# A change to a kernel

A Trainium2 kernel in Tile for eight cores. Each change is traced through the code before it is run; then its result is given, and at the end why.

## The inputs

From the reference program:

~~~python
D_MODEL = 2048
BATCH = 1
SEQ = 256
DEPTH = 2
N_MIXERS = 2
N_A = (DEPTH + 1) // 2
N_B = DEPTH // 2
CHUNK = 128
A_WIDTH = D_MODEL
A_GROUPS = 16
A_GROUP_DIM = A_WIDTH // A_GROUPS
B_HEADS = 16
B_HEAD_DIM = D_MODEL // B_HEADS
Q_BLOCK = 128
FFN_HIDDEN = ((-(-8 * D_MODEL // 3) + 255) // 256) * 256
N_MOD = 6
EPS = 1e-6
kernel_name = "hybrid_sgu_fox_adaln_trunk"
_drawn_inputs = setup_float32
def setup_float32(seed: int = 0) -> dict:
    key = jax.random.key(0)
    ks = jax.random.split(key, 24)
    D, F_H, AW = D_MODEL, FFN_HIDDEN, A_WIDTH
    nrm = lambda k, shape, s: jax.random.normal(k, shape, jnp.float32) * s
    x = nrm(ks[0], (BATCH, SEQ, D), 1.0)
    c = nrm(ks[1], (BATCH, D), 1.0)
    ada_w = nrm(ks[2], (DEPTH, D, N_MOD * D), 0.5 * D ** -0.5)
    ada_b = nrm(ks[3], (DEPTH, N_MOD * D), 0.02)
    norm_mix_g = 1.0 + nrm(ks[4], (DEPTH, D), 0.02)
    norm_ffn_g = 1.0 + nrm(ks[5], (DEPTH, D), 0.02)
    a_w_in = nrm(ks[6], (N_A, D, 2 * AW), D ** -0.5)
    a_b_in = nrm(ks[7], (N_A, 2 * AW), 0.02)
    a_ln_g = 1.0 + nrm(ks[8], (N_A, AW), 0.02)
    a_ln_b = nrm(ks[9], (N_A, AW), 0.02)
    a_w_s = nrm(ks[10], (N_A, A_GROUPS, CHUNK, CHUNK), CHUNK ** -0.5)
    a_b_s = 1.0 + nrm(ks[11], (N_A, A_GROUPS, CHUNK), 0.02)
    a_w_out = nrm(ks[12], (N_A, AW, D), AW ** -0.5)
    b_w_qkv = nrm(ks[13], (N_B, D, 3 * D), D ** -0.5)
    b_w_f = nrm(ks[14], (N_B, D, B_HEADS), 0.5 * D ** -0.5)
    b_w_in = jnp.concatenate([b_w_qkv, b_w_f], axis=-1)
    b_b_f = jax.random.uniform(ks[15], (N_B, B_HEADS), jnp.float32, 1.0, 6.0)
    b_w_out = nrm(ks[16], (N_B, D, D), D ** -0.5)
    ffn_w_gate = nrm(ks[17], (DEPTH, D, F_H), D ** -0.5)
    ffn_w_up = nrm(ks[18], (DEPTH, D, F_H), D ** -0.5)
    ffn_w_down = nrm(ks[19], (DEPTH, F_H, D), F_H ** -0.5)
    final_g = 1.0 + nrm(ks[20], (D,), 0.02)
    return {"x": x, "c": c, "ada_w": ada_w, "ada_b": ada_b,
            "norm_mix_g": norm_mix_g, "norm_ffn_g": norm_ffn_g,
            "a_w_in": a_w_in, "a_b_in": a_b_in, "a_ln_g": a_ln_g, "a_ln_b": a_ln_b,
            "a_w_s": a_w_s, "a_b_s": a_b_s, "a_w_out": a_w_out,
            "b_w_in": b_w_in, "b_b_f": b_b_f, "b_w_out": b_w_out,
            "ffn_w_gate": ffn_w_gate, "ffn_w_up": ffn_w_up, "ffn_w_down": ffn_w_down,
            "final_g": final_g}
def setup_float32(seed=0):
    import zlib
    import numpy as np
    out = dict(_drawn_inputs(seed))
    spreads = {}
    factors = {'norm_mix_g': 8.0,
     'norm_ffn_g': 6.686,
     'a_b_in': 8.0,
     'a_ln_g': 8.0,
     'a_ln_b': 8.0,
     'a_b_s': 8.0,
     'final_g': 2.874}
    for name, (base, spread) in spreads.items():
        noise = np.random.default_rng([zlib.crc32(name.encode()), seed]).standard_normal(out[name].shape)
        drawn = base * np.exp(spread * noise) if base else spread * noise
        out[name] = __import__('jax').numpy.asarray(drawn.astype(out[name].dtype))
    for name, factor in factors.items():
        out[name] = (out[name] * factor).astype(out[name].dtype)
    return out
def setup_inputs():
    return {k: jnp.asarray(v).astype(jnp.bfloat16) for k, v in setup_float32(0).items()}
~~~

## The kernel

This version passes the check below. Parts that the changes do not touch are left out, as marked.

~~~python
import concourse.bass as bass
from concourse import mybir
BF = mybir.dt.bfloat16
F32 = mybir.dt.float32
ALU = mybir.AluOpType
AF = mybir.ActivationFunctionType
AX = mybir.AxisListType
GROUPS = [list(range(8))]
EIGHT = ("core_a", "core_b", "hbm")
D = 2048
HID = 704
EPS = 1e-6
NEG = -1e30
DEPTH = 4
FENCES = {'xm10': 85, 'r1': 88, 'xm11': 94, 'o0': 102, 'o1': 112, 'xf10': 113, 'xf11': 119}
SYNC = mybir.DependencyInfo(mybir.DependencyClass.Sync, mybir.DependencyReason.DATA)
def input_shard_spec():
    return {
        "x": (None, None, EIGHT),
        "norm_mix_g": (None, EIGHT),
        "norm_ffn_g": (None, EIGHT),
        "a_ln_g": (None, EIGHT),
# ... lines 23 to 32 left out
class Kern:
    def __init__(self, tc, ins, outs, pools):
        self.tc, self.nc, self.ins, self.out = tc, tc.nc, ins, outs[0]
        self.cp, self.wp, self.ap, self.pp = pools
        self.pid = self.nc.sync.partition_id()
        self.loads, self.plan, self.last, self.tiles, self.fence = [], [], {}, {}, None
    def ps(self, name, dt=F32):
        n = 512 if dt == F32 else 1024
        return self.pp.tile([128, n], dt, name=name, tag="ps")
    def add(self, key, tag, shape, pieces):
        for part, src in pieces:
            self.plan.append((key, tag, shape, part, src))
        self.last[key] = len(self.plan)
    def pump(self, n):
        while len(self.loads) < n:
            key, tag, shape, part, src = self.plan[len(self.loads)]
            if key not in self.tiles:
                self.tiles[key] = self.wp.tile(shape, BF, name=key, tag=tag)
            with self.nc.allow_non_contiguous_dma("two gate columns per core"):
                i = self.nc.sync.dma_start(out=part(self.tiles[key]), in_=src)
            if len(self.loads) >= DEPTH:
                self.tc.add_manual_dep(i.ins, self.loads[-DEPTH].ins.name, SYNC, reason="load window")
            if self.fence is not None:
                self.tc.add_manual_dep(i.ins, self.fence.ins.name, SYNC, reason="exchange first")
                self.fence = None
            self.loads.append(i)
    def get(self, key):
        self.pump(self.last[key])
        return self.tiles[key]
    def ahead(self, name, ready):
        if name in FENCES and FENCES[name] >= len(self.loads):
            self.pump(FENCES[name])
            self.fence = ready
    def plan_cols(self, key, src):
        q = lambda k: (lambda t: t[:, 4 * k : 4 * k + 4])
        self.add(key, "w8", [128, 16, 256], [(q(k), src[:, 4 * k : 4 * k + 4]) for k in range(4)])
    def plan_gu(self, l, between=lambda: None):
        g, u = (self.ins[n][l].rearrange("(k p) c -> p k c", p=128) for n in ("ffn_w_gate", "ffn_w_up"))
        self.plan_cols(f"gu{l}_a", g[:, :, 0:256])
        between()
        self.plan_cols(f"gu{l}_b", u[:, :, 0:256])
        pieces = []
        part = lambda k, a, b: (lambda t: t[:, k, a:b])
        for q in range(8):
            k = slice(2 * q, 2 * q + 2)
            pieces.append((part(k, 0, 448), g[:, k, 256:HID]))
            pieces.append((part(k, 512, 896), u[:, k, 256:640]))
            if q % 4 == 0:
                k = slice(2 * q, 2 * q + 8)
                pieces.append((part(k, 448, 512), u[:, k, 640:HID]))
        self.add(f"gu{l}_e", "gue", [128, 16, 896], pieces)
    def plan_down(self, l, rows):
        w = self.ins["ffn_w_down"][l]
        v = w.rearrange("(r h) c -> h r c", h=HID)[:, :, bass.ds(self.pid * 256, 256)]
        for j in (5, 0, 1, 2, 3, 4) if rows else (0, 1, 5, 2, 3, 4):
            n = 128 if j < 5 else 64
            part = lambda h, n=n: (lambda t: t[0:n, h])
            if rows:
                hs = (slice(0, D // 2), slice(D // 2, D))
                self.add(f"dn{l}_{j}", f"dn{j}", [128, D], [(part(h), w[bass.ds(self.pid * HID + 128 * j, n), h]) for h in hs])
            else:
                hs = (slice(0, 4), slice(4, 8))
                self.add(f"dn{l}_{j}", f"dn{j}", [128, 8, 256], [(part(h), v[128 * j : 128 * j + n, h]) for h in hs])
    def plan_loads(self):
        ins = self.ins
# ... lines 98 to 100 left out
        def ada(l, *ms):
            for m in ms:
                self.plan_cols(f"ada{l}_{m}", mine(rows(ins["ada_w"][l]), m * D))
# ... lines 104 to 109 left out
        self.plan_gu(0, lambda: ada(0, 3))
        self.plan_down(0, True)
        ada(0, 5)
        ada(1, 1, 0)
        for i, c in enumerate(("w_q", "w_k", "w_va")):
            self.plan_cols(c, mine(bw, i * D))
        ada(1, 2)
# ... lines 117 to 119 left out
        ada(1, 5)
        self.plan_down(1, False)
    def rsqrt(self, out, in_):
        self.nc.gpsimd.tensor_tensor(out=out, in0=in_, in1=self.neghalf[:, 0 : in_.shape[1]], op=ALU.pow)
    def setup(self):
        nc, ins, cp = self.nc, self.ins, self.cp
        self.vrow = cp.tile([21, 256], BF, name="vrow")
        self.crow = cp.tile([16, 128], BF, name="crow")
        self.xin = self.ap.tile([128, 2, 256], BF, name="xin", tag="u0")
        v = self.vrow
        self.scratch = cp.tile([128, 2], F32, name="scratch")
        nc.vector.memset(self.scratch[:], 0.0)
        self.table(AF.Gelu)
        nc.scalar.dma_start(out=self.crow[:], in_=ins["c"][0].rearrange("(k p) -> k p", p=128))
        pid = nc.gpsimd.partition_id()
        ab = ins["ada_b"].rearrange("l (m c) -> (l m) c", c=D)
        nc.gpsimd.dma_start(out=v[0:12, :], in_=ab[:, bass.ds(pid * 256, 256)])
        bi = ins["a_b_in"][0].rearrange("(m c) -> m c", c=D)
        nc.gpsimd.dma_start(out=v[12:14, :], in_=bi[:, bass.ds(pid * 256, 256)])
        nc.scalar.dma_start(out=self.xin[:], in_=ins["x"][0].rearrange("(n p) c -> p n c", p=128))
        nc.scalar.dma_start(out=v[14:16, :], in_=ins["norm_mix_g"][:, :])
# ... lines 141 to 144 left out
        th = cp.tile([16, 128], F32, name="cth")
        nc.scalar.activation(th[:], self.crow[:], AF.Tanh, scale=0.5)
        self.fgrow = cp.tile([1, 256], BF, name="fgrow")
        nc.scalar.dma_start(out=self.fgrow[:], in_=ins["final_g"].rearrange("(a c) -> a c", a=1))
        self.ws = cp.tile([128, 2, 128], BF, name="ws")
        nc.scalar.dma_start(out=self.ws[:], in_=ins["a_w_s"][0].rearrange("g t s -> t g s"))
        self.bsrow = cp.tile([1, 256], BF, name="bsrow")
        nc.scalar.dma_start(out=self.bsrow[:], in_=ins["a_b_s"].rearrange("a g t -> a (g t)"))
        self.lnbb = cp.tile([128, 256], BF, name="lnbb")
        nc.scalar.dma_start(out=self.lnbb[:], in_=ins["a_ln_b"][0].partition_broadcast(128))
        self.bf = cp.tile([128, 2], BF, name="bfb")
        nc.scalar.dma_start(out=self.bf[:], in_=ins["b_b_f"][0].partition_broadcast(128))
        self.wfl = cp.tile([128, 2, 16], BF, name="wfl")
        rows = ins["b_w_in"][0][bass.ds(pid * 256, 256), 3 * D : 3 * D + 16]
        with nc.allow_non_contiguous_dma("a few gate columns"):
            nc.gpsimd.dma_start(out=self.wfl[:], in_=rows.rearrange("(j p) c -> p j c", p=128))
        self.ident = cp.tile([128, 128], BF, name="ident")
        self.identf = cp.tile([128, 128], F32, name="identf")
        self.onesf = cp.tile([128, 128], F32, name="onesf")
        self.ones = cp.tile([128, 128], BF, name="ones")
        self.neghalf = cp.tile([128, 4], F32, name="neghalf")
        nc.vector.memset(self.onesf[:], 1.0)
        nc.vector.memset(self.ones[:], 1.0)
        nc.vector.memset(self.neghalf[:], -0.5)
        self.eps = cp.tile([128, 1], F32, name="eps")
        nc.vector.memset(self.eps[:], EPS)
        nc.gpsimd.affine_select(out=self.identf[:], in_=self.onesf[:], pattern=[[-1, 128]], compare_op=ALU.is_equal, fill=0.0, base=0, channel_multiplier=1)
        nc.vector.tensor_copy(self.ident[:], self.identf[:])
        self.upper = cp.tile([128, 256], BF, name="upper")
        nc.vector.memset(self.upper[:, 128:256], 1.0)
        nc.gpsimd.affine_select(out=self.upper[:, 0:128], in_=self.ones[:], pattern=[[1, 128]], compare_op=ALU.is_ge, fill=0.0, base=0, channel_multiplier=-1)
        self.tri = cp.tile([128, 128], F32, name="tri")
        nc.vector.memset(self.tri[:], 0.0)
        nc.gpsimd.affine_select(out=self.tri[:], in_=self.tri[:], pattern=[[-1, 128]], compare_op=ALU.is_ge, fill=NEG, base=0, channel_multiplier=1)
        nc.vector.tensor_scalar(out=th[:], in0=th[:], scalar1=0.5, scalar2=0.5, op0=ALU.mult, op1=ALU.add)
        cact = cp.tile([16, 128], BF, name="cact")
        nc.vector.tensor_tensor(out=cact[:], in0=th[:], in1=self.crow[:], op=ALU.mult)
        p = self.ps("cT", BF)
        nc.tensor.transpose(p[:, 0:16], cact[:], self.ident[0:16, 0:16])
        self.cT = cp.tile([128, 16], BF, name="cT_sb")
        nc.vector.tensor_copy(self.cT[:], p[:, 0:16])
        self.cTf = cp.tile([128, 16], F32, name="cTf")
        nc.vector.tensor_copy(self.cTf[:], p[:, 0:16])
        p = self.ps("vT", BF)
        self.vec = cp.tile([128, 2, 21], F32, name="vec")
        for h in range(2):
            nc.tensor.transpose(p[:, h * 32 : h * 32 + 21], v[:, h * 128 : (h + 1) * 128], self.ident[0:21, 0:21])
            nc.vector.tensor_copy(self.vec[:, h], p[:, h * 32 : h * 32 + 21])
        self.x = [cp.tile([128, 2, 128], F32, name=f"xres{n}") for n in range(2)]
        p = self.ps("xT", BF)
        for n in range(2):
            for j in range(2):
                nc.tensor.transpose(p[:, n * 256 + j * 128 : n * 256 + j * 128 + 128], self.xin[:, n, j * 128 : (j + 1) * 128], self.ident[:])
            nc.vector.tensor_copy(self.x[n][:], p[:, n * 256 : n * 256 + 256].rearrange("p (j t) -> p j t", j=2))
        self.mod = [[None] * 6 for _ in range(2)]
    def spatial_mask(self):
        self.nc.gpsimd.affine_select(out=self.ws[:], in_=self.ws[:], pattern=[[0, 2], [-1, 128]], compare_op=ALU.is_ge, fill=0.0, base=0, channel_multiplier=1)
    def spatial_transpose(self):
        nc = self.nc
        p = self.ps("wsT_ps", BF)
        self.wsT = self.cp.tile([128, 2, 128], BF, name="wsT")
        for g in range(2):
            nc.tensor.transpose(p[:, g * 128 : (g + 1) * 128], self.ws[:, g], self.ident[:])
        nc.scalar.copy(self.wsT[:], p[:, 0:256].rearrange("p (g t) -> p g t", g=2))
    def final_gain(self):
        p = self.ps("fgb_ps")
        self.fgb = self.cp.tile([128, 256], BF, name="fgb")
        self.nc.tensor.matmul(p[:, 0:256], lhsT=self.ones[0:1, :], rhs=self.fgrow[:], start=True, stop=True)
        self.nc.scalar.copy(self.fgb[:], p[:, 0:256])
    def spatial_bias(self):
        nc = self.nc
        self.sb = self.cp.tile([128, 2, 128], F32, name="sb")
        p = self.ps("sb_ps")
        for g in range(2):
            o = p[:, g * 128 : (g + 1) * 128]
            nc.tensor.matmul(o, lhsT=self.lnbb[:, g * 128 : (g + 1) * 128], rhs=self.wsT[:, g], start=True, stop=False)
            nc.tensor.matmul(o, lhsT=self.ones[0:1, :], rhs=self.bsrow[0:1, g * 128 : (g + 1) * 128], start=False, stop=True)
        nc.scalar.copy(self.sb[:], p[:, 0:256].rearrange("p (g t) -> p g t", g=2))
    def do_ada(self, l, m):
        nc = self.nc
        w = self.get(f"ada{l}_{m}")
        p = self.ps(f"ada{l}_{m}_ps")
        for h in range(2):
            for k in range(16):
                nc.tensor.matmul(p[:, h : h + 1], lhsT=w[:, k, h * 128 : (h + 1) * 128], rhs=self.cT[:, k : k + 1], start=(k == 0), stop=(k == 15))
        t = self.cp.tile([128, 2], F32, name=f"mod{l}_{m}")
        nc.vector.tensor_tensor(out=t[:], in0=p[:, 0:2], in1=self.vec[:, :, l * 6 + m], op=ALU.add)
        self.mod[l][m] = t
        return t
    def row_parts(self, key):
        nc = self.nc
        w = self.get(key)
        acc = self.ap.tile([128, 256], F32, name="rowacc", tag="u1")
        for k in range(16):
            c = self.cTf[:, k : k + 1]
            if k == 0:
                nc.vector.tensor_scalar(out=acc[:], in0=w[:, k], scalar1=c, scalar2=None, op0=ALU.mult)
            else:
                nc.vector.scalar_tensor_tensor(out=acc[:], in0=w[:, k], scalar=c, in1=acc[:], op0=ALU.mult, op1=ALU.add)
        part = self.ap.tile([128, 2, 256], BF, name="rowpart", tag="z", bufs=2)
        nc.vector.tensor_copy(part[:, 0], acc[:])
        nc.vector.tensor_tensor(out=part[:, 1], in0=acc[:], in1=part[:, 0], op=ALU.subtract)
        return part
    def row_spread(self, part, row, out):
        nc = self.nc
        p = self.ps("row")
        for i in range(2):
            nc.tensor.matmul(p[:, 0:256], lhsT=self.ones[:], rhs=part[:, i], start=(i == 0), stop=False)
        nc.tensor.matmul(p[:, 0:256], lhsT=self.ident[0:21, row : row + 1].to_broadcast([21, 128]), rhs=self.vrow[:], start=False, stop=True)
        nc.scalar.copy(out[:], p[:, 0:256])
    def amp(self, l, s):
        t = self.cp.tile([128, 2], F32, name=f"amp{l}_{s}")
        g = self.vec[:, :, 14 + 2 * s + l]
        self.nc.vector.scalar_tensor_tensor(out=t[:], in0=self.mod[l][3 * s + 1][:], scalar=1.0, in1=g, op0=ALU.add, op1=ALU.mult)
        return t
    def xg_tiles(self, tag, s=0):
        return [self.ap.tile([128, 8, 260 if n == s else 258], BF, name=f"xg{tag}{n}", tag=f"xg{n}", bufs=2) for n in range(2)]
    def send_x(self, cc, sem, tag, n, xg, amp, sh):
        nc = self.nc
        w = xg[n].shape[2] // 2 - 1
        pk = self.ap.tile([128, 2 * w + 2], BF, name=f"pk{tag}{n}", tag=f"pk{n}")
        sq = self.ap.tile([128, 2, 128], BF, name=f"sq{tag}{n}", tag="sq", bufs=2)
        xs = self.x[n]
        def half(j):
            nc.scalar.activation(sq[:, j], xs[:, j], AF.Square)
            nc.vector.tensor_scalar(out=pk[:, j * w : j * w + 128], in0=xs[:, j], scalar1=amp[:, j : j + 1], scalar2=None, op0=ALU.mult)
        def finish():
            if w == 129:
                for j in range(2):
                    nc.vector.tensor_copy(pk[:, j * 129 + 128 : j * 129 + 129], sh()[:, j : j + 1])
            p = self.ps(f"ss{tag}{n}")
            for j in range(2):
                nc.tensor.matmul(p[:, 0:1], lhsT=sq[:, j], rhs=self.ones[:, 0:1], start=(j == 0), stop=(j == 1))
            i = nc.vector.tensor_copy(pk[:, 2 * w : 2 * w + 2].bitcast(F32), p[:, 0:1])
            self.ahead(f"x{tag}{n}", i)
            cc.remote_dma_broadcast_einops(xg[n][:].bitcast(F32), pk[:].bitcast(F32), remote_sem=sem, repeat="R p f -> S p R f")
            cc.wait_inc(sem, 16, acquire=[xg[n][:]])
        return half, finish
    def rms_of(self, tag, n, xg):
        nc = self.nc
        ss = self.ap.tile([128, 1], F32, name=f"rs{tag}{n}", tag="rs", bufs=2)
        w = xg[n].shape[2] - 2
        nc.vector.tensor_reduce(out=ss[:], in_=xg[n][:, :, w : w + 2].bitcast(F32).rearrange("p r o -> p o r"), axis=AX.X, op=ALU.add)
        nc.vector.tensor_scalar(out=ss[:], in0=ss[:], scalar1=1.0 / D, scalar2=EPS, op0=ALU.mult, op1=ALU.add)
        rc = self.ap.tile([128, 1], F32, name=f"rc{tag}{n}", tag="rc", bufs=2)
        self.rsqrt(rc[:], ss[:])
        dg = self.ap.tile([128, 128], F32, name=f"rdg{tag}{n}", tag="rdg", bufs=2)
        nc.vector.tensor_scalar(out=dg[:], in0=self.identf[:], scalar1=rc[:], scalar2=None, op0=ALU.mult)
        return rc, dg
    def rms_spread(self, dg, rb, copy=None):
        p = self.ps(dg.name + "_ps")
        self.nc.tensor.matmul(p[:, 0:128], lhsT=self.onesf[:], rhs=dg[:], start=True, stop=True)
        (copy or self.nc.scalar.copy)(rb, p[:, 0:128])
    def mm(self, o, lhs, xg, n, kt, first=True, last=True):
        w = xg[n].shape[2] // 2 - 1
        r, j = divmod(kt, 2)
        self.nc.tensor.matmul(o[:, 0:w], lhsT=lhs, rhs=xg[n][:, r, j * w : j * w + w], start=(kt == 0 and first), stop=(kt == 15 and last))
    def proj2(self, name, w, xg, n, hooks=()):
        p = self.ps(name)
        for kt in range(16):
            if kt in hooks:
                hooks[kt]()
            for h in range(2):
                self.mm(p[:, h * 256 :], w[:, kt, h * 128 : (h + 1) * 128], xg, n, kt, h == 0, h == 1)
        return p
    @staticmethod
    def two(p):
        return p[:].rearrange("p (h t) -> p h t", h=2)[:, :, 0:128]
    def table(self, func):
        self.nc.scalar.activation(self.scratch[:, 1:2], self.scratch[:, 0:1], func)
    def warm(self, k):
        p = self.ps("warm")
        for i in range(k):
            self.nc.tensor.matmul(p[:, 0:256], lhsT=self.ones[:], rhs=self.lnbb[:], start=True, stop=True)
    @staticmethod
    def gu_lhs(gu, j, s):
        if j < 2:
            return lambda kt: gu("ab"[s])[:, kt, j * 128 : (j + 1) * 128]
        c = 384 if j == 5 else (j - 2) * 128 + 512 * s
        return lambda kt: gu("e")[:, kt, c : c + 128]
    def gu_chunk(self, l, acc, gu, xg, keys, n, hooks=()):
        for k in keys:
            if n == 0:
                acc[k] = self.ps(f"gu{l}_{k[0]}{k[1]}")
            lhs = self.gu_lhs(gu, *k)
            for kt in range(16):
                if kt in hooks:
                    hooks[kt]()
                self.mm(acc[k][:, 256 * n :], lhs(kt), xg, n, kt)
    def gu_tile(self, l, acc, gu, xg, keys, kts=range(16), ns=(0, 1)):
        for k in keys:
            if k not in acc:
                acc[k] = self.ps(f"gu{l}_{k[0]}{k[1]}")
        for kt in kts:
            for k in keys:
                lhs = self.gu_lhs(gu, *k)(kt)
                for n in ns:
                    self.mm(acc[k][:, 256 * n :], lhs, xg, n, kt, n == 0, n == 1)
    def hidden(self, l, j, acc, rb):
        nc = self.nc
        hid = self.ap.tile([128, 256], BF, name=f"hid{l}_{j}", tag=f"hid{j}")
        gt = self.ap.tile([128, 256], F32, name=f"gt{l}_{j}", tag="gt", bufs=2)
        ut = self.ap.tile([128, 256], F32, name=f"ut{l}_{j}", tag="ut", bufs=2)
        b = self.ap.tile([128, 2], F32, name=f"gb{l}_{j}", tag="gb", bufs=4)
# ... lines 349 to 352 left out
        if j < 5:
# ... lines 354 to 356 left out
            nc.vector.tensor_tensor(out=v(ut), in0=self.two(pu), in1=rb[:], op=ALU.mult)
            nc.vector.scalar_tensor_tensor(out=hid[:], in0=ut[:], scalar=b[:, 1:2], in1=gt[:], op0=ALU.add, op1=ALU.mult)
            return hid, 128
        nc.scalar.activation(ut[0:64], gt[64:128], AF.Identity, bias=b[64:128, 0:1])
# ... lines 361 to 363 left out
    def down_partial(self, cc, sem, l, n, hid, dn, rcv, hooks=()):
        nc = self.nc
        prt = self.ap.tile([128, 16, 128], BF, name=f"prt{l}_{n}", tag=f"hg{2 + n}")
        p = [self.ps(f"dn{l}_{n}{b}") for b in range(4)]
        def mm(o, j):
            t, m = hid[j]
            nc.tensor.matmul(p[o // 4][:, (o % 4) * 128 : (o % 4) * 128 + 128], lhsT=dn(j)[0:m, o * 128 : (o + 1) * 128], rhs=t[0:m, n * 128 : (n + 1) * 128], start=(j == 5 and o % 4 == 0), stop=(j == 4 and o % 4 == 3))
        for j in (5, 0, 1, 2):
            for o in range(16):
# ... lines 373 to 375 left out
        for b in range(4):
# ... lines 377 to 382 left out
            if b % 2 == 0:
                nc.vector.tensor_copy(dst, src)
            else:
                i = nc.scalar.copy(dst, src)
        self.ahead(f"r{n}", i)
        cc.remote_dma_broadcast_einops(rcv[n][:], prt[:].rearrange("p (r e) t -> p r (e t)", e=2), remote_sem=sem, rearrange="R p S f -> S p R f")
        cc.wait_inc(sem, 16, acquire=[rcv[n][:]])
    def residual(self, n, j, p, g):
        self.nc.vector.scalar_tensor_tensor(out=self.x[n][:, j], in0=p, scalar=g[:, j : j + 1], in1=self.x[n][:, j], op0=ALU.mult, op1=ALU.add)
    def out_proj(self, l, w, yg, n, half):
        for o in range(2):
            p = self.ps(f"wo{l}_{n}{o}")
            for kt in range(16):
                self.nc.tensor.matmul(p[:, 0:128], lhsT=w[:, kt, o * 128 : (o + 1) * 128], rhs=yg[n][:, kt // 2, (kt % 2) * 128 : (kt % 2) * 128 + 128], start=(kt == 0), stop=(kt == 15))
            self.residual(n, o, p[:, 0:128], self.mod[l][2])
            half(o)
    def yg_tiles(self, name):
        return [self.ap.tile([128, 8, 256], BF, name=f"{name}{n}", tag=f"hg{n}") for n in range(2)]
    def send_y(self, cc, sem, y, yg, name, ready):
        self.ahead(name, ready)
        cc.remote_dma_broadcast_einops(yg[:], y, remote_sem=sem, repeat="R p f -> S p R f")
        cc.wait_inc(sem, 16, acquire=[yg[:]])
    def gelu_of(self, name, p, n, rb, i, out):
        nc = self.nc
        bias = self.uvb[:, 2 * i : 2 * i + 2]
        if n == 0:
            nc.vector.tensor_tensor(out=bias, in0=p[:].rearrange("p (h t) -> p h t", h=2)[:, :, 128], in1=self.vec[:, :, 13 - i], op=ALU.add)
        z = self.ap.tile([128, 2, 128], F32, name=name, tag="z", bufs=2)
        nc.vector.tensor_tensor(out=z[:], in0=self.two(p), in1=rb.unsqueeze(1).to_broadcast([128, 2, 128]), op=ALU.mult)
        for h in range(2):
            nc.scalar.activation(out[:, h], z[:, h], AF.Gelu, bias=bias[:, h : h + 1])
    def v_stats(self, cc, sem, n, vT, mg):
        nc = self.nc
        pv = self.ps(f"v_tok{n}", BF)
        for h in range(2):
            nc.tensor.transpose(pv[:, h * 128 : (h + 1) * 128], vT[:, h], self.ident[:])
        st = self.ap.tile([128, 6], F32, name=f"bnst{n}", tag="bnst", bufs=2)
        mv = self.ap.tile([128, 2], F32, name=f"bnmv{n}", tag="bnmv", bufs=2)
        nc.vector.bn_stats(out=st[:], in_=pv[:, 0:256])
        self.ahead(f"mv{n}", nc.vector.bn_aggr(out=mv[:], in_=st[:]))
        cc.remote_dma_broadcast_einops(mg[n][:], mv[:], remote_sem=sem, repeat="R p f -> S p R f")
        cc.wait_inc(sem, 16, acquire=[mg[n][:]])
        return pv
    def ln_stats(self, n, mg):
        nc = self.nc
        mu = self.ap.tile([128, 1], F32, name=f"mu{n}", tag="mu", bufs=2)
        nc.vector.tensor_reduce(out=mu[:], in_=mg[n][:, :, 0:1].rearrange("p r o -> p o r"), axis=AX.X, op=ALU.add)
        nc.vector.tensor_scalar(out=mu[:], in0=mu[:], scalar1=0.125, scalar2=None, op0=ALU.mult)
        dv = self.ap.tile([128, 8], F32, name=f"dv{n}", tag="dv", bufs=2)
        nc.vector.tensor_scalar(out=dv[:], in0=mg[n][:, :, 0], scalar1=mu[:], scalar2=None, op0=ALU.subtract)
        nc.vector.tensor_tensor(out=dv[:], in0=dv[:], in1=dv[:], op=ALU.mult)
        nc.vector.tensor_tensor(out=dv[:], in0=dv[:], in1=mg[n][:, :, 1], op=ALU.add)
        va = self.ap.tile([128, 1], F32, name=f"va{n}", tag="va", bufs=2)
        nc.vector.tensor_reduce(out=va[:], in_=dv[:], axis=AX.X, op=ALU.add)
        nc.vector.tensor_scalar(out=va[:], in0=va[:], scalar1=0.125, scalar2=EPS, op0=ALU.mult, op1=ALU.add)
        rs = self.ap.tile([128, 1], F32, name=f"rsv{n}", tag="rsv", bufs=2)
        self.rsqrt(rs[:], va[:])
        return mu, rs
    def sgu_gate(self, cc, sem, n, pv, st, u, yg):
        nc = self.nc
        p = self.ps(f"sp{n}")
        t = self.ap.tile([128, 2, 128], F32, name=f"spt{n}", tag="spt", bufs=2)
        def mix():
            vh = self.ap.tile([128, 256], BF, name=f"vh{n}", tag="vh", bufs=2)
            nc.vector.tensor_scalar(out=vh[:], in0=pv[:, 0:256], scalar1=st[0][:], scalar2=st[1][:], op0=ALU.subtract, op1=ALU.mult)
            for g in range(2):
                nc.tensor.matmul(p[:, g * 128 : (g + 1) * 128], lhsT=vh[:, g * 128 : (g + 1) * 128], rhs=self.wsT[:, g], start=True, stop=True)
        def affine():
            for g in range(2):
                nc.vector.scalar_tensor_tensor(out=t[:, g], in0=p[:, g * 128 : (g + 1) * 128], scalar=self.vec[:, g, 18:19], in1=self.sb[:, g], op0=ALU.mult, op1=ALU.add)
        def send():
            y = self.ap.tile([128, 2, 128], BF, name=f"y{n}", tag="y", bufs=2)
            i = nc.vector.tensor_tensor(out=y[:], in0=t[:], in1=u[:], op=ALU.mult)
            self.send_y(cc, sem, y[:].rearrange("p g t -> p (g t)"), yg[n], f"y{n}", i)
        return mix, affine, send
    def gate_logits(self, pf, xg, n):
        w = 129 - n
        for kt in range(16):
            r, j = divmod(kt, 2)
            self.nc.tensor.matmul(pf[:, 2 * n : 2 * n + 2], lhsT=xg[n][:, r, j * w : j * w + 128], rhs=self.wf[:, r, 2 * j : 2 * j + 2], start=(kt == 0), stop=(kt == 15))
        if n == 0:
            for kt in range(16):
                r, j = divmod(kt, 2)
                self.nc.tensor.matmul(pf[:, 4:6], lhsT=xg[0][:, r, j * 129 + 128 : j * 129 + 129].to_broadcast([128, 128]), rhs=self.wf[:, r, 2 * j : 2 * j + 2], start=(kt == 0), stop=(kt == 15))
    def gate_log(self, pf, n, rc):
        nc = self.nc
        if n == 0:
            self.fb = self.ap.tile([128, 2], F32, name="fb", tag="fb")
            nc.vector.tensor_tensor(out=self.fb[:], in0=pf[:, 4:6], in1=self.bf[:], op=ALU.add)
        z = self.ap.tile([128, 2], F32, name=f"fz{n}", tag="fz", bufs=2)
        nc.vector.scalar_tensor_tensor(out=z[:], in0=pf[:, 2 * n : 2 * n + 2], scalar=rc[:], in1=self.fb[:], op0=ALU.mult, op1=ALU.add)
        e = self.ap.tile([128, 2], F32, name=f"fe{n}", tag="fe", bufs=2)
        nc.scalar.activation(e[:], z[:], AF.Softplus, scale=-1.0)
        def finish():
            nc.vector.tensor_copy(self.lf[n][:, 0], e[:].unsqueeze(2).to_broadcast([128, 2, 128]))
            nc.vector.tensor_tensor(out=self.lf[n][:, 1], in0=e[:].unsqueeze(2).to_broadcast([128, 2, 128]), in1=self.lf[n][:, 0], op=ALU.subtract)
# ... lines 479 to 492 left out
    def qkv_evac(self, p, n, i, rb, out):
# ... lines 494 to 501 left out
        t = self.ap.tile([128, 2, 128], F32, name=f"qkvt{i}{n}", tag="z", bufs=2)
# ... lines 503 to 505 left out
    def v_direct(self, w, xg, rc, hooks):
        p = self.ps("va1")
        for kt in range(16):
            if kt in hooks:
                hooks[kt]()
            r, j = divmod(kt, 2)
            self.nc.tensor.matmul(p[:, 0:256], lhsT=xg[1][:, r, j * 128 : (j + 1) * 128], rhs=w[:, kt], start=(kt == 0), stop=(kt == 15))
        vt = self.ap.tile([128, 2, 128], BF, name="vtok1", tag="vtok1")
        self.nc.scalar.activation(vt[:], p[:, 0:256].rearrange("p (h d) -> p h d", h=2), AF.Copy, scale=rc[:])
        return vt
    def scores(self, n, q, ks, bm):
# ... lines 517 to 522 left out
        s = self.ap.tile([128, 2, kn], F32, name=f"s{n}", tag=f"s{n}")
        nm = self.ap.tile([128, 2], F32, name=f"nm{n}", tag="nm", bufs=2)
        rsum = self.ap.tile([128, 2], F32, name=f"rsum{n}", tag="rsum", bufs=2)
        pr = self.ap.tile([128, 2, kn], BF, name=f"pr{n}", tag=f"pr{n}")
        dg = self.ap.tile([128, 2, 128], BF, name=f"pdg{n}", tag="pdg", bufs=2)
# ... lines 528 to 531 left out
        def norm():
            nc.vector.reciprocal(rsum[:], rsum[:])
            for h in range(2):
                nc.vector.tensor_scalar(out=dg[:, h], in0=self.ident[:], scalar1=rsum[:, h : h + 1], scalar2=None, op0=ALU.mult)
        return pr, dg, norm
    def v_tok(self, n, vb):
        nc = self.nc
        p = self.ps(f"vt{n}", BF)
        for h in range(2):
            nc.tensor.transpose(p[:, h * 128 : (h + 1) * 128], vb[:, h], self.ident[:])
        vt = self.ap.tile([128, 2, 128], BF, name=f"vtok{n}", tag=f"vtok{n}")
        nc.vector.tensor_copy(vt[:], p[:, 0:256].rearrange("p (h d) -> p h d", h=2))
        return vt
    def probs(self, n, pr, dg, norm):
        nc = self.nc
        ptb = self.ap.tile([128, 2, n + 1, 128], BF, name=f"ptb{n}", tag=f"ptb{n}")
        pt = [self.ps(f"pt{n}{h}") for h in range(2)]
        for h in range(2):
            for c in range(n + 1):
                nc.tensor.matmul(pt[h][:, c * 128 : c * 128 + 128], lhsT=pr[:, h, c * 128 : (c + 1) * 128], rhs=dg[:, h], start=True, stop=True)
        for h in range(2):
            (nc.scalar.copy if h < n else nc.vector.tensor_copy)(ptb[:, h], pt[h][:, 0 : (n + 1) * 128].rearrange("p (c t) -> p c t", t=128))
        return ptb
    def attend(self, cc, sem, n, ptb, vt, og):
# ... lines 556 to 560 left out
        o = self.ap.tile([128, 256], BF, name=f"o{n}", tag="y", bufs=2)
# ... lines 562 to 567 left out
    def run(self):
        nc, tc, ins = self.nc, self.tc, self.ins
        mod = self.do_ada
        def block(shared, sems):
            return tc.collective(replica_groups=GROUPS, shared_outs=[t[:] for t in shared], sems=sems)
# ... lines 573 to 577 left out
        mg = [self.ap.tile([128, 8, 2], F32, name=f"mvg{n}", tag=f"mvg{n}") for n in range(2)]
        amp = self.amp(0, 0)
        rb = [self.ap.tile([128, 128], F32, name=f"rbm0{n}", tag="rb", bufs=2) for n in range(2)]
        u = [self.ap.tile([128, 2, 128], F32, name=f"u{n}", tag=f"u{n}") for n in range(2)]
        self.uvb = self.ap.tile([128, 4], F32, name="uvb", tag="uvb")
        yg = self.yg_tiles("yg")
        xf = self.xg_tiles("f0", 1)
        wfs = self.cp.tile([128, 8, 4], BF, name="wfs")
        self.wf = self.cp.tile([128, 8, 4], BF, name="wf")
        with block(xg + mg + yg + xf + [self.wf], 9) as cc:
# ... lines 588 to 595 left out
            vT = [self.ap.tile([128, 2, 128], BF, name=f"vT{n}", tag="vT", bufs=2) for n in range(2)]
            pv = {}
            dgs = [self.rms_of("m0", n, xg)[1] for n in range(2)]
            def rms(n):
                return lambda: self.rms_spread(dgs[n], rb[n][:])
            def stats(n):
                def f():
                    pv[n] = self.v_stats(cc, cc.sems[2 + n], n, vT[n], mg)
                return f
            p = self.proj2("v0", self.get("w_v"), xg, 0, {11: rms(0)})
            self.gelu_of("zv0", p, 0, rb[0][:], 0, vT[0])
            p = self.proj2("v1", self.get("w_v"), xg, 1, {3: rms(1), 13: stats(0)})
            self.gelu_of("zv1", p, 1, rb[1][:], 0, vT[1])
            p = self.proj2("u0", self.get("w_u"), xg, 0, {2: self.spatial_transpose, 11: stats(1)})
            g0 = self.sgu_gate(cc, cc.sems[4], 0, pv[0], self.ln_stats(0, mg), u[0], yg)
            self.gelu_of("zu0", p, 0, rb[0][:], 1, u[0])
            p = self.proj2("u1", self.get("w_u"), xg, 1, {2: self.spatial_bias, 8: g0[0], 13: self.final_gain})
            g0[1](), g0[2]()
            st1 = self.ln_stats(1, mg)
            g1 = self.sgu_gate(cc, cc.sems[5], 1, pv[1], st1, u[1], yg)
            mod(0, 2)
            g1[0]()
            self.gelu_of("zu1", p, 1, rb[1][:], 1, u[1])
            self.table(AF.Silu)
            g1[1](), g1[2]()
            mod(0, 4)
            amp = self.amp(0, 1)
            shift = lambda: self.mod[0][3]
            half, go0 = self.send_x(cc, cc.sems[6], "f0", 0, xf, amp, shift)
            self.warm(8)
            self.out_proj(0, self.get("w_out0"), yg, 0, half)
            self.warm(6)
            go0()
            half, go1 = self.send_x(cc, cc.sems[7], "f0", 1, xf, amp, shift)
            self.out_proj(0, self.get("w_out0"), yg, 1, half)
            mod(0, 3)
            acc = {}
            gu0 = lambda c: self.get("gu0_" + c)
            rbf = self.ap.tile([128, 2, 128], F32, name="rbf0", tag="rbf")
            keys = [(0, 0), (1, 0), (0, 1), (1, 1)]
            go1()
        dg = self.rms_of("f0", 0, xf)[1]
        self.gu_chunk(0, acc, gu0, xf, keys, 0)
        self.rms_spread(dg, rbf[:, 0])
        dg = self.rms_of("f0", 1, xf)[1]
        self.gu_chunk(0, acc, gu0, xf, keys[0:2], 1)
        self.rms_spread(dg, rbf[:, 1])
        self.gu_chunk(0, acc, gu0, xf, keys[2:4], 1)
        hid = {j: self.hidden(0, j, acc, rbf) for j in range(2)}
# ... lines 645 to 651 left out
        rcv = [self.ap.tile([128, 8, 256], BF, name=f"rcv{n}", tag=f"hg{4 + n}") for n in range(2)]
# ... lines 653 to 655 left out
        with block(rcv + xm + og + xg, 8) as cc:
            self.table(AF.Softplus)
            self.down_partial(cc, cc.sems[0], 0, 0, hid, lambda j: self.get(f"dn0_{j}"), rcv)
            mod(0, 5)
            go = {}
            def reduce(n):
                half, go[n] = self.send_x(cc, cc.sems[2 + n], "m1", n, xm, go["amp"], lambda: self.mod[1][0])
                for j in range(2):
                    p = self.ps(f"dsum{n}{j}")
                    for r in range(8):
                        nc.tensor.matmul(p[:, 0:128], lhsT=self.ident[:], rhs=rcv[n][:, r, j * 128 : (j + 1) * 128], start=(r == 0), stop=(r == 7))
                    self.residual(n, j, p[:, 0:128], self.mod[0][5])
                    half(j)
            def after0():
                mod(1, 1)
                go["amp"] = self.amp(1, 0)
                reduce(0)
            def after1():
                mod(1, 0)
                self.warm(2)
                go[0]()
            self.down_partial(cc, cc.sems[1], 0, 1, hid, lambda j: self.get(f"dn0_{j}"), rcv, {0: after0, 1: after1})
            rb = [self.ap.tile([128, 128], F32, name=f"rbm1{n}", tag="rb", bufs=2) for n in range(2)]
            q, ks, vb = ([self.ap.tile([128, 2, 128], BF, name=f"{c}b{n}", tag=f"{c}b{n}") for n in range(2)] for c in "qkv")
            self.qkvb = self.ap.tile([128, 6], F32, name="qkvb", tag="qkvb")
            pf = self.ps("pf")
            self.bm = [self.ap.tile([128, 2, 128 + 128 * n], F32, name=f"bm{n}", tag=f"bm{n}") for n in range(2)]
            self.lf = [self.ap.tile([128, 2, 2, 128], BF, name=f"lf{n}", tag=f"lf{n}") for n in range(2)]
            rc = {}
            dgs = {}
            def rms1(n):
                rc[n], dgs[n] = self.rms_of("m1", n, xm)
                return self.gate_log(pf, n, rc[n])
            def spread(n):
                self.rms_spread(dgs[n], rb[n][:], nc.vector.tensor_copy)
            vt, sm, pb = {}, {}, {}
            def score(n):
                sm[n] = self.scores(n, q[n], ks, self.bm[n])
            def prob(n):
                if n == 0:
                    vt[0] = self.v_tok(0, vb[0])
                pb[n] = self.probs(n, *sm[n])
# ... lines 698 to 700 left out
            def attend(n):
                self.attend(cc, cc.sems[4 + n], n, pb[n], vt, og)
            p = self.proj2("q0", self.get("w_q"), xm, 0, {5: lambda: spread(0), 10: lambda: reduce(1)})
            self.table(AF.Exp)
            self.qkv_evac(p, 0, 0, rb[0][:], q[0])
            p = self.proj2("k0", self.get("w_k"), xm, 0, {3: lambda: go[1](), 6: lambda: self.bias_tile(0)})
            self.qkv_evac(p, 0, 1, rb[0][:], ks[0])
            p = self.proj2("va0", self.get("w_va"), xm, 0, {9: lambda: score(0)})
            self.qkv_evac(p, 0, 2, rb[0][:], vb[0])
            sm[0][2]()
            self.gate_logits(pf, xm, 1)
            self.table(AF.Softplus)
            def second_gate():
                go["lf"] = rms1(1)
                self.table(AF.Exp)
            def weigh():
                attend(0)
                go["lf"]()
            def first_prob():
                prob(0)
                second_gate()
            p = self.proj2("q1", self.get("w_q"), xm, 1, {8: first_prob, 14: weigh})
            mod(1, 2)
            spread(1)
            self.qkv_evac(p, 1, 0, rb[1][:], q[1])
            p = self.proj2("k1", self.get("w_k"), xm, 1, {10: lambda: self.bias_tile(1)})
            self.qkv_evac(p, 1, 1, rb[1][:], ks[1])
            vt[1] = self.v_direct(self.get("w_va"), xm, rc[1], {9: lambda: score(1)})
            sm[1][2]()
            self.out_proj(1, self.get("w_out1"), og, 0, lambda j: None)
            prob(1)
            mod(1, 4)
            go["amp"] = self.amp(1, 1)
            half, go[2] = self.send_x(cc, cc.sems[6], "f1", 0, xg, go["amp"], None)
# ... lines 735 to 739 left out
            xt = self.ap.tile([128, 2, 256], F32, name="xtok", tag="bm1")
            def tokens(n):
                p = self.ps(f"xt{n}")
                for j in range(2):
                    nc.tensor.transpose(p[:, j * 128 : (j + 1) * 128], self.x[n][:, j], self.identf[:])
                nc.scalar.copy(xt[:, n], p[:, 0:256])
            tokens(0)
            self.warm(18)
            acc = {}
            rbf = self.ap.tile([128, 2, 128], F32, name="rbf1", tag="rbf")
            gu1 = lambda c: self.get("gu1_" + c)
            half, go[3] = self.send_x(cc, cc.sems[7], "f1", 1, xg, go["amp"], lambda: self.mod[1][3])
            self.out_proj(1, self.get("w_out1"), og, 1, half)
            mod(1, 3)
            self.warm(4)
            go[3]()
            tokens(1)
            dg = self.rms_of("f1", 0, xg)[1]
            self.gu_chunk(1, acc, gu1, xg, keys[0:2], 0)
            self.rms_spread(dg, rbf[:, 0])
            dg = self.rms_of("f1", 1, xg)[1]
            self.warm(4)
            self.gu_chunk(1, acc, gu1, xg, keys[0:2], 1)
            self.rms_spread(dg, rbf[:, 1])
            for n in range(2):
                self.gu_chunk(1, acc, gu1, xg, keys[2:4], n)
        g2b = self.ap.tile([128, 256], F32, name="g2b", tag="u0")
        hg = [self.ap.tile([128, 8, 256], BF, name=f"hg1_{j}", tag=f"hg{j}") for j in range(6)]
        widths = (256, 128, 128)
        fg = [self.ap.tile([128, 8, wd + 2], BF, name=f"fg{i}", tag=("xg0", "xg1", "s1")[i], bufs=(2, 2, 1)[i]) for i, wd in enumerate(widths)]
        with block(hg + fg, 9) as cc:
            def send(j):
                t, m = self.hidden(1, j, acc, rbf)
                cc.remote_dma_broadcast_einops(hg[j][0:m], t[0:m], remote_sem=cc.sems[j], repeat="R p f -> S p R f")
                cc.wait_inc(cc.sems[j], 16, acquire=[hg[j][:]])
            send(0), send(1)
            self.gu_tile(1, acc, gu1, xg, ea, range(8))
            self.gu_tile(1, acc, gu1, xg, eb, range(8))
            self.gu_tile(1, acc, gu1, xg, ea + eb, range(8, 12))
            self.gu_tile(1, acc, gu1, xg, ea[0:1], range(12, 16))
            send(5)
            self.gu_tile(1, acc, gu1, xg, ea[1:3], range(12, 16))
            send(2)
            self.gu_tile(1, acc, gu1, xg, eb[0:2], range(12, 16))
            send(3)
            self.gu_tile(1, acc, gu1, xg, eb[2:4], range(12, 16))
            send(4)
            part = self.row_parts("ada1_5")
            out = self.out[0].rearrange("(n p) c -> n p c", p=128)
            def down(p, n, js, a, b, group):
                for j in js:
                    m = 128 if j < 5 else 64
                    for r in range(8):
                        nc.tensor.matmul(p, lhsT=hg[j][0:m, r, n * 128 : (n + 1) * 128], rhs=self.get(f"dn1_{j}")[0:m, r, a:b], start=(j == group[0] and r == 0), stop=(j == group[-1] and r == 7))
            def add_to(x, p, a, b):
                t = self.ap.tile([128, 256], F32, name="ft", tag="gt", bufs=2)[:, a:b]
                nc.vector.tensor_tensor(out=t, in0=p, in1=g2b[:, a:b], op=ALU.mult)
                nc.vector.tensor_tensor(out=x, in0=t, in1=x, op=ALU.add)
            def send_out(i, n, p, a, b):
                x = xt[:, n, a:b]
                add_to(x, p, a, b)
                pk = self.ap.tile([128, b - a + 2], BF, name=f"fpk{i}", tag=f"pk{i}")
                sq = self.ap.tile([128, 256], BF, name=f"fsq{i}", tag="sq", bufs=2)
                nc.scalar.activation(sq[:, a:b], x, AF.Square, accum_out=pk[:, b - a : b - a + 2].bitcast(F32))
                nc.vector.tensor_tensor(out=pk[:, 0 : b - a], in0=x, in1=self.fgb[:, a:b], op=ALU.mult)
                cc.remote_dma_broadcast_einops(fg[i][:].bitcast(F32), pk[:].bitcast(F32), remote_sem=cc.sems[6 + i], repeat="R p f -> S p R f")
                cc.wait_inc(cc.sems[6 + i], 16, acquire=[fg[i][:]])
            p0, p1, pa, pb = (self.ps(f"dn1_{c}") for c in ("c0", "c1", "c1a", "c1b"))
            first, then = (0, 1, 5, 2), (3, 4)
            for js in (first[0:2], first[2:4]):
                down(p0[:, 0:256], 0, js, 0, 256, first + then)
                down(p1[:, 0:256], 1, js, 0, 256, first)
            self.row_spread(part, 11, g2b)
            down(p0[:, 0:256], 0, then, 0, 256, first + then)
            self.table(AF.Sqrt)
            add_to(xt[:, 1], p1[:, 0:256], 0, 256)
            send_out(0, 0, p0[:, 0:256], 0, 256)
            down(pa[:, 0:128], 1, then, 0, 128, then)
            send_out(1, 1, pa[:, 0:128], 0, 128)
            down(pb[:, 0:128], 1, then, 128, 256, then)
            send_out(2, 1, pb[:, 0:128], 128, 256)
        def total(i):
            ss = self.ap.tile([128, 1], F32, name=f"oss{i}", tag="oss", bufs=3)
            wd = widths[i]
            nc.vector.tensor_reduce(out=ss[:], in_=fg[i][:, :, wd : wd + 2].bitcast(F32).rearrange("p r o -> p o r"), axis=AX.X, op=ALU.add)
            return ss
        def rstd(n, ss, bias):
            rs = self.ap.tile([128, 1], F32, name=f"ors{n}", tag="ors", bufs=2)
            nc.scalar.activation(rs[:], ss[:], AF.Sqrt, scale=1.0 / D, bias=bias[:])
            nc.vector.reciprocal(rs[:], rs[:])
            return rs
        rs = rstd(0, total(0), self.eps)
        ot = self.ap.tile([128, 8, 256], BF, name="ot0", tag="hg0")
        nc.vector.tensor_scalar(out=ot[:, 0:5], in0=fg[0][:, 0:5, 0:256], scalar1=rs[:], scalar2=None, op0=ALU.mult)
        nc.scalar.activation(ot[:, 5:8], fg[0][:, 5:8, 0:256], AF.Copy, scale=rs[:])
        nc.sync.dma_start(out=out[0], in_=ot[:].rearrange("p r c -> p (r c)"))
        ss = total(1)
        nc.vector.tensor_scalar(out=ss[:], in0=ss[:], scalar1=1.0 / D, scalar2=EPS, op0=ALU.mult, op1=ALU.add)
        rs = rstd(1, total(2), ss)
        for q in range(2):
            ot = self.ap.tile([128, 4, 256], BF, name=f"ot1{q}", tag=f"hg{1 + q}")
# ... lines 841 to 845 left out
def kernel(tc, ins, outs):
    with tc.sbuf_pool(name="const", bufs=1) as cp, tc.sbuf_pool(name="wts", bufs=1) as wp0, tc.sbuf_pool(name="w8", bufs=8) as wp, tc.sbuf_pool(name="act", bufs=1) as ap, tc.psum_pool(name="ps", bufs=8) as pp:
        k = Kern(tc, ins, outs, (cp, wp, ap, pp))
        k.wp = WPool(wp, wp0)
        T = mybir.EngineType
        with tc.manual_schedule(engines={T.PE, T.SP, T.Activation, T.DVE, T.Pool}):
            k.run()
class WPool:
    def __init__(self, ring, one):
        self.ring, self.one = ring, one
    def tile(self, shape, dt, name, tag):
        return (self.ring if tag == "w8" else self.one).tile(shape, dt, name=name, tag=tag)
~~~

## The check

Each version is built for the chip and then run in the instruction-level simulator with its race detector on. The run must end, and the outputs must be finite and agree with the reference within bounds. A version can fail by a data race, a semaphore race, a deadlock, NaN or inf, wrong values, a read of memory that it has not written, or a refusal by the build. The simulator fills memory that was never written with NaN and refuses most reads of bytes that still belong to an earlier tile. Tile gives a tile its slot at its first write; tiles of one tag take their slots in the order in which the code first writes them, while other ready work may be reordered; a deadlock over slots is found when the kernel is built.

## Change 1, to the kernel above

~~~diff
--- before.py
+++ after.py
@@ -234,13 +234,18 @@
     def row_parts(self, key):
         nc = self.nc
         w = self.get(key)
-        acc = self.ap.tile([128, 256], F32, name="rowacc", tag="u1")
+        acc = [self.ap.tile([128, 256], F32, name=f"rowacc{i}", tag=tag) for i, tag in enumerate(("u1", "bm0", "s0"))]
         for k in range(16):
+            i = 2 if k % 8 in (2, 5, 7) else k % 2
+            eng = nc.gpsimd if i == 2 else nc.vector
             c = self.cTf[:, k : k + 1]
-            if k == 0:
-                nc.vector.tensor_scalar(out=acc[:], in0=w[:, k], scalar1=c, scalar2=None, op0=ALU.mult)
+            if k < 3:
+                eng.tensor_scalar(out=acc[i][:], in0=w[:, k], scalar1=c, scalar2=None, op0=ALU.mult)
             else:
-                nc.vector.scalar_tensor_tensor(out=acc[:], in0=w[:, k], scalar=c, in1=acc[:], op0=ALU.mult, op1=ALU.add)
+                eng.scalar_tensor_tensor(out=acc[i][:], in0=w[:, k], scalar=c, in1=acc[i][:], op0=ALU.mult, op1=ALU.add)
+        for i in (1, 2):
+            nc.vector.tensor_tensor(out=acc[0][:], in0=acc[0][:], in1=acc[i][:], op=ALU.add)
+        acc = acc[0]
         part = self.ap.tile([128, 2, 256], BF, name="rowpart", tag="z", bufs=2)
         nc.vector.tensor_copy(part[:, 0], acc[:])
         nc.vector.tensor_tensor(out=part[:, 1], in0=acc[:], in1=part[:, 0], op=ALU.subtract)
~~~

### Trace

1. The diff has one hunk, inside `row_parts`.
 - `acc` becomes a list of three [128, 256] F32 tiles from `self.ap` (bufs=1), with tags `u1` (as before), `bm0` and `s0`.
 - `i` and `eng` pick an accumulator and an engine by `k`; index 2 goes to `nc.gpsimd`.
 - The test `k == 0` becomes `k < 3`, and both operations now address `acc[i]`.
 - Two `nc.vector.tensor_tensor` adds fold `acc[1]` and `acc[2]` into `acc[0]`, and the name is rebound.
 - No PSUM bank, semaphore number, load plan entry or exchange is altered.

2. Which accumulator does each trip touch, and is each written before it is read? The expression `2 if k % 8 in (2, 5, 7) else k % 2` gives, for k = 0 to 7: 0, 1, 2, 1, 0, 2, 0, 2. For k = 8 to 15 it repeats: 0, 1, 2, 1, 0, 2, 0, 2.
 - k=0 writes `acc[0]` with `tensor_scalar`, k=1 writes `acc[1]`, and k=2 writes `acc[2]`. All three satisfy `k < 3`.
 - k=3 is the first `scalar_tensor_tensor`; it reads `acc[1]`, filled at k=1 over all 256 columns.
 - k=5 reads `acc[2]`, filled at k=2. k=4 reads `acc[0]`, filled at k=0.
 - The last trip, k=15, updates `acc[2]`.
 The first three trips therefore initialise three different tiles, and none is read before its first write.

3. Does the sum remain complete? `acc[0]` takes k = 0, 4, 6, 8, 12, 14 (six terms). `acc[1]` takes 1, 3, 9, 11 (four). `acc[2]` takes 2, 5, 7, 10, 13, 15 (six). That is sixteen terms, each once. The closing loop `for i in (1, 2)` adds `acc[1]` and then `acc[2]` into `acc[0]`, so nothing is doubled or lost. Only the F32 association changes. After `acc = acc[0]`, `part[:, 0]` and the remainder `part[:, 1]` are formed from the full sum exactly as before, so `row_spread` receives the same meaning.

4. Who else holds the slots? `row_parts` is called once in the printed code, at `part = self.row_parts("ada1_5")`, after `send(4)`.
 - `u1`: its earlier tile is `u[1]`, written by `gelu_of("zu1", ...)` and read in `g1[2]()` in the first block. It is long finished, and this tag is unchanged.
 - `bm0`: its earlier tile is `self.bm[0]`, [128, 2, 128] F32, or 1024 bytes per partition. It is passed to `scores` in `score(0)` in the second block. `bm1` is the tag reused by `xtok`; `bm0` is a different tag.
 - `s0`: its earlier tile is `s0` in `scores`, [128, 2, kn] F32. The printed code uses `pr` and `dg`, not `s`, afterwards. `fg[2]` takes `s1`, not `s0`.
 The new tiles come later in code order than those users, and Tile makes the first write wait for the release of the earlier tile. The bodies of `scores` and `bias_tile` are partly left out; no printed line hands `s0` or `bm0` to anything after the second block.

5. Could the new tiles collide with memory that other cores write? The shared outputs of the last block are `hg + fg`, with tags `hg0` to `hg5`, `xg0`, `xg1` and `s1`. None is `u1`, `bm0` or `s0`. A remote arrival cannot land on an accumulator.

6. Does space grow? Each accumulator is 256 × 4 = 1024 bytes per partition. `bm0` already has 1024 bytes. `s0` is at least 1024 if `kn` is 128 for n=0, but the line defining `kn` is left out. Even a smaller former size would grow the tag by less than 1 KiB.

7. Are the GpSimd operands legal in memory? `w[:, k]` is a bf16 [128, 256] slice of an SBUF weight tile, `c` is `self.cTf[:, k : k + 1]`, an F32 [128, 1] SBUF column, and `acc[2]` is F32 in SBUF. None is PSUM, which the Trainium skill's PSUM page forbids to GpSimd. All start at partition 0, so two-input quadrant rules are not touched on either engine. `cTf` is written in `setup` under that name, by a full 16-column copy. Whether GpSimd accepts `scalar_tensor_tensor` with a pointer scalar is a question: the Trainium skill does not say so for this opcode. The kernel already issues a floating `tensor_tensor` with `ALU.pow` there; that shows elementwise arithmetic on the engine but not this exact instruction. This stays a residual risk, not a finding.

8. Are successive Pool updates of `acc[2]` ordered? The GPSIMD page of the Trainium skill warns that consecutive Pool instructions are no barrier between Q7 cores, each core owning sixteen partitions. Here k=2 writes partition p and k=5 reads the same partition p, which belongs to the same core, so the cross-core hazard does not arise. Tile also tracks the dependency through `acc[2]` and emits any needed wait.

9. Is the crossing from Pool to Vector ordered? The second closing add on Vector reads `acc[2]`, last written by Pool at k=15. Both accesses name one Tile tile, so Tile records a read-after-write edge and supplies the semaphore. Manual scheduling fixes instruction order on the engines; the printed code puts no critical section round these lines. The Vector self-dependencies on `acc[0]` and `acc[1]` are tracked in the same way.

10. Can Pool now stall in a cycle? Pool waits for `ada1_5`. `self.get(key)` pumps its four loads before the instructions; the plan has `ada(1, 5)` ahead of `plan_down(1, False)`, so no later down-weight load is required first. The w8 slot is released by earlier weights, whose readers precede this point. Pool's new work follows `send(4)` in code order, so all six `hg` exchanges are issued before it on every core. The later `send_out` depends on `part` through `g2b`, but the accumulation needs nothing from `send_out`. No cycle appears, even if exchanges are issued from Pool. The weight tile's release now awaits Pool as well as Vector, without closing a loop.

11. Does shared-port contention matter? Vector's two-input updates and Pool's reads exclude one another on the shared pair, by the SBUF page of the Trainium skill. That costs time and changes no value.

12. Weighing: the indices, sums, slots and orderings all close. The riskiest new access is Vector's read of `acc[2]` after Pool's k=15 write, closed by the tracked edge on the tile in `in1=acc[i][:]`. The only remaining doubt is acceptance of `scalar_tensor_tensor` on GpSimd, on which nothing printed speaks against it. The forecast is that the version passes.

Verdict before the run: it passes the check (chance of passing: 77 in 100).

### Result

The version was refused by the build.

~~~text
ValueError: I-2944: Engine Pool is invalid for TensorScalarPtr instruction. Must be DVE. A scalar_tensor_tensor runs only on the Vector engine (DVE), and the compiler refuses the program. Use nc.vector.scalar_tensor_tensor
~~~

## Trying a fix

The message names engine Pool, instruction TensorScalarPtr, and says a `scalar_tensor_tensor` must run on DVE. Step 7 left that acceptance open as a risk. The changed line `eng = nc.gpsimd if i == 2 else nc.vector` sends k = 2, 5, 7, 10, 13, 15 to Pool. At k=2 the call is `tensor_scalar`; at k=5 the first `eng.scalar_tensor_tensor` reaches Pool, and four more follow. No other printed line issues one there. The repair has to give Pool a multiply and an add in a form it accepts, keeping its six-term share. `rsqrt` already issues `tensor_tensor` on Pool, so the product becomes a `tensor_tensor` against `c` broadcast over 256 columns, followed by a second one that adds. The same form at k=2 leaves no pointer scalar on Pool. Moving these trips to Vector would undo the change.

~~~diff
--- before.py
+++ after.py
@@ -238,10 +238,14 @@
         for k in range(16):
             i = 2 if k % 8 in (2, 5, 7) else k % 2
-            eng = nc.gpsimd if i == 2 else nc.vector
             c = self.cTf[:, k : k + 1]
-            if k < 3:
-                eng.tensor_scalar(out=acc[i][:], in0=w[:, k], scalar1=c, scalar2=None, op0=ALU.mult)
+            if i == 2:
+                prod = acc[2] if k == 2 else self.ap.tile([128, 256], F32, name=f"rowprod{k}", tag="ut", bufs=2)
+                nc.gpsimd.tensor_tensor(out=prod[:], in0=w[:, k], in1=c.to_broadcast([128, 256]), op=ALU.mult)
+                if k > 2:
+                    nc.gpsimd.tensor_tensor(out=acc[2][:], in0=acc[2][:], in1=prod[:], op=ALU.add)
+            elif k < 2:
+                nc.vector.tensor_scalar(out=acc[i][:], in0=w[:, k], scalar1=c, scalar2=None, op0=ALU.mult)
             else:
-                eng.scalar_tensor_tensor(out=acc[i][:], in0=w[:, k], scalar=c, in1=acc[i][:], op0=ALU.mult, op1=ALU.add)
+                nc.vector.scalar_tensor_tensor(out=acc[i][:], in0=w[:, k], scalar=c, in1=acc[i][:], op0=ALU.mult, op1=ALU.add)
         for i in (1, 2):
             nc.vector.tensor_tensor(out=acc[0][:], in0=acc[0][:], in1=acc[i][:], op=ALU.add)
~~~

Pool now gets only `tensor_tensor` calls in `row_parts`, so the refused instruction is gone. The five product tiles use the two `ut` slots at their present size of 1024 bytes; earlier `ut` tiles end with `send(4)`, and each product is freed by its add. The sixteen terms still count once. Risks are the broadcast operand beside bf16 on Pool, and the reused `bm0` and `s0` slots, whose users are partly left out. Both look small. Chance of passing: 87 in 100.

The patched version passed the check.

The run confirms that the build accepts the products and adds on Pool and that the outputs agree; the patched version was not run on a chip. The patch cures the fault: Pool keeps its six terms. It gives up the fused form, so each of five trips takes two Pool instructions and a `ut` slot. No run tested the k=2 rewrite alone, and of the two calls sent to Pool the message names `scalar_tensor_tensor` alone, so its need is not proven.

## Why change 1 failed

The deciding rule comes from the message: `scalar_tensor_tensor`, used here as a multiply-add with a pointer scalar, runs only on the Vector engine, whatever other elementwise work Pool accepts. Before the change these lines were safe because `row_parts` called `nc.vector` for all sixteen trips.

On a chip. The build refuses this version, so no program exists and nothing reaches a chip.

The trace in hindsight. Step 7 reached the right line and asked the right question, then left it as "a residual risk, not a finding". The precedent it cited, the `tensor_tensor` with `ALU.pow` in `rsqrt`, is a different instruction with two tensor inputs and no pointer scalar, and step 7 itself said that it does not show this one. The patched version uses that same call on Pool, though with `mult` and `add`, a bf16 input and a broadcast operand, which `rsqrt` does not show and the passing run does. Step 12 then counted silence as support, and its forecast of a pass was wrong.

The printed code gave a hint: every `scalar_tensor_tensor` printed in the passing kernel is on `nc.vector`, while the printed Pool compute calls are only `tensor_tensor` and `affine_select`. That is a pattern, not a rule, yet it left all six new Pool calls, the `tensor_scalar` at k=2 included, without a printed precedent. Steps 7 and 12 raised no question about that `tensor_scalar`, so step 12's "only remaining doubt" was one too few; the runs do not show whether it would have been accepted, since the patched version replaces it too.

Step 2's schedule and step 3's counts of six, four and six are right. The patched version keeps the three accumulators, their tags and Vector's closing read of `acc[2]`, and it passed. That bears out steps 4 and 9 for the slots and the crossing from Pool to Vector, which the refused build never reached.

To carry over. When a change swaps the engine object under an existing call, check each opcode separately for that engine: `scalar_tensor_tensor` is Vector only, and another elementwise call that the kernel already runs on Pool does not vouch for it.
